# A change to a kernel

A Trainium2 kernel in Tile. Each change is traced through the code before it is run; then its result is given, and at the end why.

## The inputs

From the reference program:

~~~python
D_MODEL = 1024
BATCH = 1
SEQ = 512
DEPTH = 2
DEC_BATCH = 1
DEC_SEQ = 32
PAST_LEN = 512
CHUNK = 64
N_EVEN = (DEPTH + 1) // 2
N_ODD = DEPTH // 2
MIX_WIDTH = D_MODEL
SB_WIDTH = MIX_WIDTH // 2
SB_HEAD_DIM = 64
N_SB_HEADS = SB_WIDTH // SB_HEAD_DIM
SB_SCALE = SB_HEAD_DIM ** -0.5
Q_BLOCK = 128
D_RNN = MIX_WIDTH // 2
N_LRU_BLOCKS = 8
LRU_BLOCK = D_RNN // N_LRU_BLOCKS
CONV_W = 4
LRU_C = 8.0
IN_WIDTH = 3 * SB_WIDTH + 2 * D_RNN
POOL_WINDOWS = (2, 4, 8, 16)
N_POOL_GROUPS = len(POOL_WINDOWS)
POOL_GROUP = D_MODEL // N_POOL_GROUPS
POOL_BUF = max(POOL_WINDOWS) - 1
D_FF = -(-8 * D_MODEL // (3 * 256)) * 256
EPS = 1e-6
kernel_name = "stickbreak_rglru_pool_streaming_step"
_drawn_inputs = setup_inputs
def setup_inputs(seed: int = 0) -> dict:
    key = jax.random.key(seed)
    ks = jax.random.split(key, 32)
    def nrm(k, shape, scale=1.0):
        return jax.random.normal(k, shape, jnp.float32) * scale
    a0 = jax.random.uniform(ks[14], (N_EVEN, D_RNN), jnp.float32, minval=0.9, maxval=0.999) ** (1.0 / LRU_C)
    return {
        "x_prompt": nrm(ks[0], (BATCH, SEQ, D_MODEL)),
        "x_sample": nrm(ks[1], (DEC_BATCH, DEC_SEQ, D_MODEL)),
        "cache_sb_k": nrm(ks[2], (N_EVEN, DEC_BATCH, PAST_LEN, N_SB_HEADS, SB_HEAD_DIM)),
        "cache_sb_v": nrm(ks[3], (N_EVEN, DEC_BATCH, PAST_LEN, N_SB_HEADS, SB_HEAD_DIM)),
        "state_lru_h": nrm(ks[4], (N_EVEN, DEC_BATCH, D_RNN), 0.5),
        "state_lru_conv": nrm(ks[5], (N_EVEN, DEC_BATCH, CONV_W - 1, D_RNN)),
        "state_pool": nrm(ks[6], (N_ODD, DEC_BATCH, POOL_BUF, D_MODEL)),
        "hyb_w_in": nrm(ks[7], (N_EVEN, D_MODEL, IN_WIDTH), D_MODEL ** -0.5),
        "hyb_conv_w": nrm(ks[8], (N_EVEN, CONV_W, D_RNN), CONV_W ** -0.5),
        "hyb_conv_b": nrm(ks[9], (N_EVEN, D_RNN), 0.01),
        "hyb_rg_w": nrm(ks[10], (N_EVEN, N_LRU_BLOCKS, LRU_BLOCK, LRU_BLOCK), LRU_BLOCK ** -0.5),
        "hyb_rg_b": nrm(ks[11], (N_EVEN, D_RNN), 0.01),
        "hyb_ig_w": nrm(ks[12], (N_EVEN, N_LRU_BLOCKS, LRU_BLOCK, LRU_BLOCK), LRU_BLOCK ** -0.5),
        "hyb_ig_b": nrm(ks[13], (N_EVEN, D_RNN), 0.01),
        "hyb_lambda": jnp.log(a0) - jnp.log1p(-a0),
        "hyb_w_out": nrm(ks[15], (N_EVEN, MIX_WIDTH, D_MODEL), MIX_WIDTH ** -0.5),
        "pool_w": nrm(ks[16], (N_ODD, N_POOL_GROUPS, POOL_GROUP, POOL_GROUP), POOL_GROUP ** -0.5),
        "pool_scale": 1.0 + nrm(ks[17], (N_ODD, D_MODEL), 0.1),
        "norm_mix": 1.0 + nrm(ks[18], (DEPTH, D_MODEL), 0.1),
        "norm_ffn": 1.0 + nrm(ks[19], (DEPTH, D_MODEL), 0.1),
        "ffn_gate": nrm(ks[20], (DEPTH, D_MODEL, D_FF), D_MODEL ** -0.5),
        "ffn_up": nrm(ks[21], (DEPTH, D_MODEL, D_FF), D_MODEL ** -0.5),
        "ffn_down": nrm(ks[22], (DEPTH, D_FF, D_MODEL), D_FF ** -0.5),
        "norm_final": 1.0 + nrm(ks[23], (D_MODEL,), 0.1),
    }
def setup_inputs(seed=0):
    import zlib
    import numpy as np
    out = dict(_drawn_inputs(seed))
    spreads = {}
    factors = {'hyb_rg_b': 8.0, 'hyb_ig_b': 8.0}
    for name, (base, spread) in spreads.items():
        noise = np.random.default_rng([zlib.crc32(name.encode()), seed]).standard_normal(out[name].shape)
        drawn = base * np.exp(spread * noise) if base else spread * noise
        out[name] = __import__('jax').numpy.asarray(drawn.astype(out[name].dtype))
    for name, factor in factors.items():
        out[name] = (out[name] * factor).astype(out[name].dtype)
    return out
~~~

## The kernel

This version passes the check below. Parts that the changes do not touch are left out, as marked.

~~~python
import math
from contextlib import ExitStack
import concourse.bass as bass
import concourse.tile as tile
from concourse import mybir
from concourse.masks import make_identity
from concourse._compat import with_exitstack
F32 = mybir.dt.float32
F32R = mybir.dt.float32r
AF = mybir.ActivationFunctionType
ALU = mybir.AluOpType
P = 128
NS, NP = 32, 512
T = NS + NP
HN = T // 2
HALVES = ((0, slice(0, HN)), (1, slice(HN, T)))
LAST = (slice(0, NS + 256), slice(NS + 256, T))
D = 1024
KD = D // P
NH, DH = 8, 64
DR = 512
DFF = 2816
EPS = 1e-6
LT = 547
WINDOWS = (2, 4, 8, 16)
@with_exitstack
def kernel_body(
    ctx: ExitStack,
    tc: tile.TileContext,
    x_prompt, x_sample, cache_k, cache_v, st_h, st_conv, st_pool,
# ... lines 31 to 33 left out
):
    nc = tc.nc
    ve, ac, gp, pe = nc.vector, nc.scalar, nc.gpsimd, nc.tensor
    cst = ctx.enter_context(tc.tile_pool(name="cst", bufs=1))
    big = ctx.enter_context(tc.tile_pool(name="big", bufs=1))
    s2 = ctx.enter_context(tc.tile_pool(name="s2", bufs=2))
# ... lines 40 to 42 left out
    def opened(name, side, bufs=1):
# ... lines 44 to 47 left out
    hg, hp = opened("hp", "right")
    wg, wp = opened("wp", "right", 3)
    uid = [0]
    def nm(s):
        uid[0] += 1
        return f"{s}_{uid[0]}"
    def accp():
        return pacc.tile([P, 2, 512], F32, tag="acc", name=nm("acc"))
    def small(t="sm"):
        return psm.tile([P, 512], F32, tag=t, name=nm(t))
    turn = {"sA": 0, "sB": 0}
    def scr(t):
        i = turn[t] % 3 + 3 * (t == "sB")
        turn[t] += 1
        return sl.tile([P, 1024], F32, tag=f"w{i}", name=nm(t))
    rr = lambda ap: ap.bitcast(F32R)
    def half(ap):
        return ap.rearrange("p (a b) -> p a b", a=2)
    nosync = mybir.DependencyInfo(mybir.DependencyClass.NoSync, mybir.DependencyReason.DATA)
    phases = [[], []]
    def phase(table):
        ins = ac.preload_act_table_set(table).ins
        for p in phases[1]:
            tc.add_manual_dep(ins, p.name, nosync, reason="table")
        phases[0], phases[1] = [ins], []
    def act(*a, **k):
        i = ac.activation(*a, **k).ins
        for p in phases[0]:
            tc.add_manual_dep(i, p.name, nosync, reason="table")
# ... lines 77 to 88 stand in the diff
    make_identity(nc, ident)
    ones = cst.tile([P, P], F32, name="ones")
    gp.memset(ones, 1.0)
    eps = cst.tile([P, 1], F32, name="eps")
    gp.memset(eps, EPS)
    vec = cst.tile([96, P], F32, name="vec")
    flat = lambda a, r: a.rearrange(r, p=P)
    for r0, n, src in (
        (0, 16, flat(norm_mix, "l (k p) -> (l k) p")),
        (16, 16, flat(norm_ffn, "l (k p) -> (l k) p")),
        (32, 8, flat(norm_final, "(k p) -> k p")),
# ... lines 100 to 103 left out
        (72, 4, flat(ig_b[0], "(k p) -> k p")),
        (76, 4, flat(lam[0], "(k p) -> k p")),
        (80, 4, flat(st_h[0, 0], "(k p) -> k p")),
        (84, 12, flat(st_conv[0, 0], "i (k p) -> (i k) p")),
    ):
        gp.dma_start(vec[r0 : r0 + n], src)
    m01 = cst.tile([P, NS], F32, name="m01")
    gp.memset(m01, 1.0)
    for j in range(4):
        gp.affine_select(m01[32 * j : 32 * j + 32], m01[32 * j : 32 * j + 32], pattern=[[-1, NS]],
                         compare_op=ALU.is_gt, fill=0.0, base=0, channel_multiplier=1)
# ... lines 115 to 123 stand in the diff
        raw = wp.tile([P, 8, P], F32, tag="raw", name=nm("raw"))
        nc.sync.dma_start(raw[:, :nk], src.rearrange("(k p) m -> p k m", p=P))
        hi = wp.tile([P, 8, P], F32R, tag="whi", name=nm("whi"))
        ac.activation(hi[:, :nk], raw[:, :nk], AF.Copy)
        lo = wp.tile([P, 8, P], F32R, tag="wlo", name=nm("wlo"))
        ve.tensor_tensor(lo[:, :nk], raw[:, :nk], hi[:, :nk].bitcast(F32), op=ALU.subtract)
        return hi, lo
    def mm3(ps, w, wi, xh, xl, first, last, parts):
        wh, wl = w
        seq = [(wh, xh), (wh, xl), (wl, xh)]
        for j, (a, b) in enumerate(seq):
            for h, s in parts:
                pe.matmul(ps[:, h, : s.stop - s.start], lhsT=a[:, wi, :], rhs=b[:, s],
                          start=first and j == 0, stop=last and j == 2)
    def gemm_steps(ps, src, xh, xl, order=None, parts=HALVES):
# ... lines 139 to 141 left out
        def one(pos, j, i):
            if j == 0:
                w[0] = load_w(src[pos * P : (pos + step) * P, :], step)
            mm3(ps, w[0], i, xh[pos + i], xl[pos + i], pos + j == 0, pos + j == n - 1, parts)
        return [lambda a=(pos, j, i): one(*a)
                for pos in range(0, n, step) for j, i in enumerate(order or range(step))]
    def gemm(*a, **k):
        for f in gemm_steps(*a, **k):
            f()
    x = big.tile([P, KD, T], F32, name="x")
    def finish_rs(ss, parts):
        rt = s2.tile([P, 8], F32, tag="rt", name=nm("rt"), bufs=1)
        for r, c0, c1 in parts:
            act(rt[r, c0:c1], ss[r, c0:c1], AF.Sqrt, bias=eps[r], scale=1.0 / D)
            ve.reciprocal(rt[r, c0:c1], rt[r, c0:c1])
        return rt
    def spread(r, rt, ts):
        pb = small(), small()
        for t, s in enumerate(ts):
            n = s.stop - s.start
            o = pb[0][:, P * t : P * t + n] if t < 4 else pb[1][:, :n]
            pe.transpose(o, rt[:n, t : t + 1].to_broadcast([n, P]), ident[:n, :n])
        ac.activation(r[:, ts[0].start : ts[3].stop], pb[0], AF.Copy)
        ac.activation(r[:, ts[4]], pb[1][:, : ts[4].stop - ts[4].start], AF.Copy)
    class Norm:
        def __init__(self, gcol):
            self.gcol = gcol
            self.xh, self.xl = [], []
            self.acc = s2.tile([P, T + NS], F32, tag="nacc", name=nm("nacc"), bufs=1)[:, :T]
        def square(self, k):
            if k == 0:
                ac.activation(self.acc, x[:, k], AF.Square)
            else:
                t = s2.tile([P, T + NS], F32, tag="nsq", name=nm("nsq"), bufs=1)[:, :T]
                ac.activation(t, x[:, k], AF.Square)
                ve.tensor_add(self.acc, self.acc, t)
        def tiles(self, k):
            return [lp.tile([P, T], F32R, tag=f"x{p}{k}", name=nm("x" + p)) for p in "hl"]
        def split(self, k, f=None):
            g = col(self.gcol + k)
            h, l = self.tiles(k)
            (f or ac.activation)(h, x[:, k], AF.Copy, scale=g)
            ve.scalar_tensor_tensor(l, x[:, k], g, h.bitcast(F32), op0=ALU.mult, op1=ALU.subtract)
            self.xh.append(h)
            self.xl.append(l)
        def add(self, k):
            self.split(k)
            self.square(k)
        def rs_tok(self, parts):
            phase("sqrt_and_others")
            pr = small()
            sl = []
            for r0, c, a in parts:
                o = (slice(r0, r0 + a.shape[1]), c, c + 1)
                pe.matmul(pr[o[0], c : c + 1], lhsT=a, rhs=ones[:, 0:1], start=True, stop=True)
                sl.append(o)
            return finish_rs(pr, [(slice(0, P), 0, 4)] + sl[4:])
        def rs(self):
            r = self.r = s2.tile([P, T], F32, tag="rs", name=nm("rs"), bufs=1)
            ts = [slice(P * t, min(T, P * (t + 1))) for t in range(5)]
            rt = self.rs_tok([(0, t, self.acc[:, s]) for t, s in enumerate(ts)])
            return lambda: spread(r, rt, ts)
    class Norm2(Norm):
        def tiles(self, k):
            b = fb(k, "xs")
            return rr(b[:, :T]), rr(b[:, T:])
    class Forms(Norm):
# ... lines 209 to 212 left out
        def tmp(self, i):
            b = hp.tile([P, T], F32, tag=f"h{'hl'[i % 2]}{self.t0 + i // 2}", name=nm("tmp"))
            return b[:, :HN], b[:, HN:]
# ... lines 216 to 225 left out
        def put(self, n, j, src, scale=None):
            h, l = [t[:, j] for t in self.form(n)]
            if scale is None:
                ac.activation(h, src, AF.Copy)
                ve.tensor_tensor(l, src, h.bitcast(F32), op=ALU.subtract)
            else:
                ac.activation(h, src, AF.Copy, scale=scale)
                ve.scalar_tensor_tensor(l, src, scale, h.bitcast(F32), op0=ALU.mult, op1=ALU.subtract)
        def add(self, k):
            j, g = k % 4, col(self.gcol + k)
            x0, x1 = x[:, k, :HN], x[:, k, HN:]
            if k < 4:
# ... lines 238 to 241 left out
                ve.tensor_tensor(d, x0, x1, op=ALU.subtract)
                self.put("n1", j, d, g)
            else:
                d, g0 = self.d[j], col(self.gcol + j)
                (t, q), (r, _) = self.tmp(2 + 2 * (j % 3)), self.tmp(3 + 2 * (j % 3))
                ac.activation(t, x1, AF.Copy, scale=g)
                ve.scalar_tensor_tensor(q, d, g0, t, op0=ALU.mult, op1=ALU.add)
                self.put("n2", j, q, -1.0)
                self.put("b21", j, x0, g)
                ve.scalar_tensor_tensor(r, x[:, j, HN:], g0, t, op0=ALU.mult, op1=ALU.subtract)
                self.put("t3", j, r, -1.0)
                ve.scalar_tensor_tensor(q, x0, g, q, op0=ALU.mult, op1=ALU.subtract)
# ... lines 254 to 256 left out
    class LateForms(Forms):
        def block(self, k, h):
# ... lines 259 to 263 left out
            return [t[:, HN * (j % 2) : HN * (j % 2 + 1)] for t in self.f["b12", j - j % 2]]
        def tmp2(self, i):
            return [hp.tile([P, T], F32R if i > 3 else F32, tag=f"h{p}{i}", name=nm("tmp")) for p in "hl"]
        def add(self, k, at):
            gk, (j, i) = col(self.gcol + k), (k % 4, k % 4 // 2)
            bs = [(x[:, k, s], *self.block(k, h)) for h, s in HALVES]
            for src, h, _ in bs:
                ac.activation(h, src, AF.Copy, scale=gk)
            sq = self.acc if k == 0 else hp.tile([P, T], F32, tag=f"h{'hl'[k % 2]}0", name=nm("nsq"))
            ac.activation(sq, x[:, k], AF.Square)
            def low():
                for src, h, l in bs:
                    ve.scalar_tensor_tensor(l, src, gk, h.bitcast(F32), op0=ALU.mult, op1=ALU.subtract)
# ... lines 277 to 283 left out
            if k < 4:
                h, l = [b[:, j] for b in self.form("n1")]
                at(1, lambda: ve.tensor_tensor(d, x[:, k, :HN], x[:, k, HN:], op=ALU.subtract))
                at(2, lambda: ac.activation(h, d, AF.Copy, scale=gk))
                at(3, lambda: ve.scalar_tensor_tensor(l, d, gk, h.bitcast(F32), op0=ALU.mult, op1=ALU.subtract))
            else:
                at(1, lambda: ac.activation(t, x[:, k, HN:], AF.Copy, scale=gk))
        def sum(self, n, i, at):
            g = lambda k: col(self.gcol + k)
            d, t, q = [b[i] for b in (self.d, self.t, self.q)]
            o = d if n == "t3" else q
            h, l = [b[:, 2 * i : 2 * i + 2] for b in self.form(n)]
            def value():
                for j in range(2):
                    k = 2 * i + j
                    if n == "n2":
                        ve.scalar_tensor_tensor(q[:, j], d[:, j], g(k), t[:, j], op0=ALU.mult, op1=ALU.add)
                    elif n == "t3":
                        ve.scalar_tensor_tensor(d[:, j], x[:, k, HN:], g(k), t[:, j], op0=ALU.mult, op1=ALU.subtract)
                    else:
                        ve.scalar_tensor_tensor(q[:, j], x[:, 4 + k, :HN], g(4 + k), q[:, j], op0=ALU.mult, op1=ALU.subtract)
# ... lines 305 to 339 stand in the diff
        gp.memset(t, 0.0)
        wv = src[0].rearrange("(c two) i o -> two i c o", two=2)
        gp.dma_start(t[0:64, :, 0:64], wv[0])
        gp.dma_start(t[64:128, :, 64:128], wv[1])
    sp = cst.tile([P, 4], F32, name="sp")
    lq_ = cst.tile([P, 4], F32, name="lq_")
    ly = cst.tile([P, 4], F32, name="ly")
    ly2 = cst.tile([P, 4], F32, name="ly2")
    lam4 = cols[:, 76:80]
    phase("exp_and_others")
    ac.activation(lq_, lam4, AF.Abs)
    act(lq_, lq_, AF.Exp, scale=-1.0)
    ve.tensor_scalar(ly, lq_, 2.0, None, op0=ALU.add)
# ... lines 353 to 355 left out
    ve.tensor_scalar(lq_, ly2, 1.0 / 17, 1.0 / 15, op0=ALU.mult, op1=ALU.add)
    for n in (13, 11, 9, 7, 5, 3, 1):
        ve.tensor_mul(lq_, lq_, ly2)
        ve.tensor_scalar(lq_, lq_, 1.0 / n, None, op0=ALU.add)
    ve.tensor_mul(lq_, lq_, ly)
    ve.tensor_scalar(ly2, lam4, -1.0, 0.0, op0=ALU.mult, op1=ALU.max)
    ve.scalar_tensor_tensor(sp, lq_, 2.0, ly2, op0=ALU.mult, op1=ALU.add)
    spm4 = cst.tile([P, 4], F32, name="spm4")
    ve.tensor_scalar(spm4, sp, -4.0, None, op0=ALU.mult)
    sp2 = cst.tile([P, 4], F32, name="sp2")
    ve.tensor_scalar(sp2, sp, 2.0, None, op0=ALU.mult)
# ... lines 367 to 382 stand in the diff
            ve.scalar_tensor_tensor(Y[:, :LT], U[:, i : i + LT], col(48 + 4 * i + c), Y[:, :LT],
# ... lines 384 to 389 stand in the diff
            for s, e in ((0, 274), (274, LT)):
                pg = small("z" if s else "sm")
                pe.matmul(pg[:, : e - s], lhsT=bd[:, c, :], rhs=Y[:, s:e], start=True, stop=True)
                act(dst[:, s:e], pg[:, : e - s], AF.Tanh, bias=gb[:, gi + c : gi + c + 1], scale=0.5)
        ve.scalar_tensor_tensor(ti[:, :LT], ti[:, :LT], 1.0, Y[:, :LT], op0=ALU.add, op1=ALU.mult)
# ... lines 395 to 414 stand in the diff
            pe.transpose(pst[:8, P * c : P * (c + 1)], stt[:, c, :], ident)
        sto = s2.tile([P, 512], F32, tag="wt", name="sto")
        ve.tensor_copy(sto[:8], pst[:8])
        gp.dma_start(h_p[0], sto[0:1])
# ... lines 419 to 428 stand in the diff
    kcT = []
    def cached_k(p):
        pk = small()
        for t in range(4):
            o = 512 * (t % 2) + P * p
            pe.transpose(pk[:, P * t : P * (t + 1)], kraw[t // 2][:, o : o + P], ident)
# ... lines 435 to 442 stand in the diff
    def stick(w, f):
        n = w.shape[1]
        r = f[:, ::-1]
        ve.tensor_tensor_scan(r, r, r, 1.0, op0=ALU.mult, op1=ALU.min)
        ve.tensor_mul(w[:, : n - 1], w[:, : n - 1], f[:, 1:n])
    def unit_z(p, i):
        N = P * (i + 1)
        wt, ft = scr("sA"), scr("sB")
        for r in range(2):
            s = slice(64 * r, 64 * r + 64)
            zp = small("z")
            if i:
                (qh, ql), (kh, kl) = parts["q", p], parts["k", p]
                for j, (a, b) in enumerate(((qh, kh), (ql, kh), (qh, kl))):
# ... lines 457 to 460 left out
            act(f, zp[:, :N], AF.Sigmoid, scale=-1.0)
# ... lines 462 to 467 left out
    def unit_t(p, i, r):
        N = P * (i + 1)
        pw = small()
        for j in range(i + 1):
            pe.transpose(pw[:, P * j : P * (j + 1)], wts[p, i][:, r * N + P * j : r * N + P * (j + 1)], ident)
        wt = s2.tile([P, 512], F32, tag="wt", name=nm("wt"))
        ac.activation(wt[:, :N], pw[:, :N], AF.Copy)
        wts[p, i, r] = wt
    def unit_o(p, i):
        po = small()
# ... lines 478 to 481 left out
        d = slice(NS + P * i, NS + P * (i + 1))
        ac.activation(mh[p][:, d], po[:, :P], AF.Copy)
        ve.tensor_tensor(ml[p][:, d], po[:, :P], mh[p][:, d].bitcast(F32), op=ALU.subtract)
    wts = {}
    def k_tok(p):
        pk = small()
        for t in range(4):
            pe.transpose(pk[:, P * t : P * (t + 1)], kT[p][:, NS + P * t : NS + P * (t + 1)], ident)
        ko = big.tile([P, 512], F32, tag="ko", name=nm("ko"))
        ac.activation(ko, pk, AF.Copy)
        nc.sync.dma_start(k_p[0, 0].rearrange("(t p) h d -> p t (h d)", p=P)[:, :, P * p : P * (p + 1)],
                          ko.rearrange("p (t c) -> p t c", t=4))
    def k_smp(p):
        pk = small()
        pe.transpose(pk[:NS, :P], kT[p][:, 0:NS], ident)
        ks = big.tile([P, 512], F32, tag="ko", name=nm("ks"))
        ac.activation(ks[:NS, :P], pk[:NS, :P], AF.Copy)
        nc.sync.dma_start(k_s[0, 0].rearrange("t h d -> t (h d)")[:, P * p : P * (p + 1)], ks[:NS, :P])
    def v_tok(p):
        pk = small()
        for t in range(4):
            pe.transpose(pk[:, P * t : P * (t + 1)], vT[p][:, NS + P * t : NS + P * (t + 1)], ident)
        ac.activation(vtm[:, :, P * p : P * (p + 1)], pk.rearrange("p (t c) -> p t c", t=4), AF.Copy)
    def v_smp(p):
        pk = small()
        pe.transpose(pk[:NS, :P], vT[p][:, 0:NS], ident)
        ac.activation(vsm[:, P * p : P * (p + 1)], pk[:NS, :P], AF.Copy)
# ... lines 509 to 519 stand in the diff
        def q_out(ps):
            q = hp.tile([P, T], F32, tag=f"hh{8 + p}", name=nm("q"))
            ve.scalar_tensor_tensor(half(q[:, :T]), ps[:, :, :HN], DH ** -0.5, rsv, op0=ALU.mult, op1=ALU.mult)
            qT.append(q)
            split_in("q", p, q)
        def k_out(ps):
            k = hp.tile([P, T], F32, tag=f"hl{8 + p}", name=nm("k"))
            ve.tensor_mul(half(k[:, :T]), ps[:, :, :HN], rsv)
            kT.append(k)
# ... lines 529 to 535 stand in the diff
    def steps(src, xh, xl, out, **k):
        ps = []
        def first(f):
            ps.append(accp())
            fs.extend(gemm_steps(ps[0], src, xh, xl, **k))
        fs = []
        def go(j):
            if j == 0:
                first(None)
            fs[j]()
            if j == KD - 1:
                out(ps[0])
        return [lambda j=j: go(j) for j in range(KD)]
# ... lines 549 to 551 left out
    at = big.tile([P, P], F32, tag="at", name="at")
    def sample_z(r):
        s = slice(64 * r, 64 * r + 64)
        zp, zq = small("z"), small("z")
        for p in range(4):
            o = slice(32 * p, 32 * p + 32)
# ... lines 558 to 560 left out
        z, f = [scr(t)[:, :T] for t in ("sA", "sB")]
        for t, sg in ((f, -1.0), (z, 1.0)):
            act(t[:, 0:512], zp, AF.Sigmoid, scale=sg)
            act(t[:, 512:T], zq[:, :NS], AF.Sigmoid, scale=sg)
# ... lines 565 to 568 left out
    def sample_t(r, new):
        z = wts["s", r]
        pw = small()
        wt = s2.tile([P, 512], F32, tag="wt", name=nm("wt"))
        if new:
            pe.transpose(pw[:NS, :P], z[:, 512:T], ident)
            ac.activation(wt[:NS, :P], pw[:NS, :P], AF.Copy)
        else:
            for j in range(4):
                pe.transpose(pw[:, P * j : P * (j + 1)], z[:, P * j : P * (j + 1)], ident)
            ac.activation(wt, pw, AF.Copy)
        wts["s", r, new] = wt
    def sample_o(r):
        wt, wn = wts["s", r, 0], wts["s", r, 1]
        po = small()
# ... lines 584 to 588 left out
        for p in range(4):
            o = slice(32 * p, 32 * p + 32)
            ve.tensor_copy(at[o, 64 * r : 64 * r + 64], po[o, 64 * p : 64 * p + 64])
    def sample_out():
        pt = small()
        pe.transpose(pt[:, :P], at, ident)
        for p in range(4):
            ac.activation(mh[p][:, 0:NS], pt[:, NS * p : NS * (p + 1)], AF.Copy)
        for p in range(4):
            ve.tensor_tensor(ml[p][:, 0:NS], pt[:, NS * p : NS * (p + 1)], mh[p][:, 0:NS].bitcast(F32), op=ALU.subtract)
    def gate(c):
        def out(ps):
            g = hp.tile([P, T], F32, tag=f"hh{4 + c}", name=nm("G"))
            ve.tensor_mul(half(g), ps[:, :, :HN], rsv)
            t = s2.tile([P, T], F32, tag=("nacc", "nsq")[c % 2], name=nm("gt"), bufs=1)
            ac.activation(t, g, AF.Square, scale=0.044715 ** 0.5)
            ve.scalar_tensor_tensor(t, t, 1.0, g, op0=ALU.add, op1=ALU.mult)
            act(t, t, AF.Tanh, scale=(2.0 / math.pi) ** 0.5)
            ve.scalar_tensor_tensor(t, t, 1.0, g, op0=ALU.add, op1=ALU.mult)
            ve.scalar_tensor_tensor(t, t, 0.5, H[c], op0=ALU.mult, op1=ALU.mult)
            h = hp.tile([P, T], F32R, tag=f"hh{4 + c}", name=nm("mh"))
            l = hp.tile([P, T], F32R, tag=f"hl{4 + c}", name=nm("ml"))
            ac.activation(h, t, AF.Copy)
            ve.tensor_tensor(l, t, h.bitcast(F32), op=ALU.subtract)
            mh.append(h)
            ml.append(l)
        return steps(W0[:, 2048 + P * c : 2048 + P * (c + 1)], n0.xh, n0.xl, out)
    def add_x(ps, m):
        ve.tensor_add(half(x[:, m]), half(x[:, m]), ps[:, :, :HN])
    n1 = []
    def mix_out(m):
        def out(ps):
            add_x(ps, m)
# ... lines 622 to 633 stand in the diff
    free = 0
    for z, t, fs, a in sorted(us, key=lambda u: u[0]):
        t = max(z + 8, t, free)
        free = t + 3
        small_ones += [(z, fs[0], *a), (t, fs[1], *a, 0), (t + 1, fs[1], *a, 1), (free, fs[2], *a)]
# ... lines 639 to 645 stand in the diff
                g(*a)
    assert not small_ones
    v_out()
    lg.__exit__(None, None, None)
    lp2 = ctx.enter_context(tc.tile_pool(name="lp2", bufs=1, side="left", reuse_waits="tile"))
    def fb(i, n):
        return lp2.tile([P, 2176 if i == 12 else 1088], F32, tag=f"fb{i}", name=nm(n))
    spare, held = list(range(6)), {}
    def slot(n, dt=F32):
        i = spare.pop(0)
        t = (sl if i < 6 else sl2).tile([P, 1024], dt, tag=f"w{i}", name=nm(n))
        held[id(t)] = t, i
        return t
    def give(*ts):
        for t in ts:
            spare.append(held.pop(id(t))[1])
    v = lambda ap: ap.rearrange("p (u k m) -> p u k m", u=2, k=4)
    PAIRS = DFF // P // 2
    class Steps:
        def __init__(self):
            self.now, self.todo = 0, []
        def later(self, n, f):
            self.todo.append((self.now + n, f))
# ... lines 669 to 680 left out
    class Supply:
        def __init__(self, l, plain=False):
            self.l, self.raw, self.w, self.start = l, {}, {}, None
            self.ops = []
            for fp in range(PAIRS):
                self.base = 22 * fp - (6 if plain else 8) * bool(fp)
# ... lines 687 to 694 left out
        def rows(self, fp, at):
            fs, hs = self.due(fp)
            for (t0, t1), (f, h) in zip(at, [(f, h) for h in hs for f in fs[::2]]):
# ... lines 698 to 700 left out
                self.split(t1, (f // 2, h), (f // 2, h))
        def row(self, f, h):
            return [t.rearrange("p (i c) -> p i c", i=2)[:, f % 2] for t in self.need((f // 2, h))]
        def op(self, at, cost, f):
            self.ops.append((self.base + at, cost, f))
# ... lines 706 to 710 left out
        def split(self, at, n, *drop):
            def go():
                hi, lo, raw = slot(f"h{n[0]}", F32R), slot(f"l{n[0]}", F32R), self.raw[n]
                ac.activation(hi, raw, AF.Copy)
                ve.tensor_tensor(lo, raw, hi.bitcast(F32), op=ALU.subtract)
                self.w[n] = hi, lo
                give(*[self.raw.pop(d) for d in drop])
            self.op(at, 2, go)
        def blocks(self, at, n, *which):
            def go(t):
                for b, (f, kh) in enumerate(which):
                    for u, src in enumerate((ffn_gate, ffn_up)):
                        w = src[self.l][512 * kh : 512 * (kh + 1), P * f : P * (f + 1)].rearrange("(k p) m -> p k m", p=P)
                        if b:
                            gp.dma_start(v(t)[:, u], w, accum_op=ALU.add)
# ... lines 726 to 728 left out
        def add(self, at, n, a, b, *drop):
# ... lines 730 to 734 left out
        def pair(self, fp):
# ... lines 736 to 739 left out
            self.split(-11, n("a11"))
            self.split(-9, n("t1"))
            self.add(-8, n("t2"), n("t1"), n("a11"), n("t1"), n("a11"))
            self.blocks(-6, n("t3"), (f1, 0), (f0, 0))
            self.rows(fp, ((-4, 2), (-3, 3)))
            self.split(0, n("t2"))
            self.blocks(0, n("a12"), (f0, 1))
            self.blocks(2, n("a22"), (f1, 1))
            self.split(4, n("t3"), n("t3"))
            self.split(6, n("a12"))
            self.add(7, n("t4"), n("t2"), n("a12"), n("t2"), n("a12"))
            self.split(8, n("a22"), n("a22"))
            self.split(10, n("t4"), n("t4"))
        def plain(self, fp):
            for j, (t0, t1) in enumerate(((-20, -12), (-18, -10), (-9, -5), (-8, -4))):
                n = f"a{j // 2 + 1}{j % 2 + 1}", fp
                self.blocks(t0, n, (2 * fp + j // 2, j % 2))
                self.split(t1, n, n)
# ... lines 758 to 770 left out
    n1.append(Forms(16, 8))
    n1[0].add(0)
    n1[0].add(1)
    for m in range(2, KD):
# ... lines 775 to 778 left out
    hp = ctx.enter_context(tc.tile_pool(name="hp2", bufs=1, side="right", reuse_waits="tile"))
# ... lines 780 to 786 left out
    def hidden(n, t, f, hid):
        a, b = [hp.tile([P, T], F32R, tag=f"h{p}{f % 6}", name=nm("h" + p)) for p in "hl"]
        def low():
            ve.tensor_tensor(b, t, a.bitcast(F32), op=ALU.subtract)
            hid[f] = a, b
        beat.later(n, lambda: ac.activation(a, t, AF.Copy))
        beat.later(n + 1, low)
    def plain(sup, nin, hid):
        s, out = [sc.tile([P, 2 * T], F32, tag=t, bufs=1, name=nm(t)).rearrange("p (f c) -> p f c", f=2) for t in "su"]
        acc = {}
        def mm(i, us, k, bank=None):
            for u in us:
                n = f"a{i + 1}{k // 4 + 1}", 0
                wh, wl = [v(w)[:, u, k % 4] for w in sup.need(n)]
                for h in range(2):
                    if k == 0:
                        acc[i, u, h] = bank()[:, :HN]
                    bh, bl = nin.block(k, h)
                    for j, (a, b) in enumerate(((wh, bh), (wh, bl), (wl, bh))):
                        pe.matmul(acc[i, u, h], lhsT=a, rhs=b, start=k == 0 and j == 0, stop=k == KD - 1 and j == 2,
# ... lines 807 to 809 left out
        def gate_out(i):
            for h, c in HALVES:
# ... lines 812 to 814 left out
        def up_out(i):
            for h, c in HALVES:
# ... lines 817 to 819 left out
    def strassen(sup, nin, fp, hid):
        st = {}
        def product(i, u):
            if i == 0 and u == 0:
                st["s"], st["u"] = [sc.tile([P, 2 * T], F32, tag=t, bufs=1, name=nm(t)).rearrange("p (f c) -> p f c", f=2) for t in "su"]
            if i == 0:
                st["abc", u] = [sc.tile([P, HN], F32, tag=t, name=nm(t)) for t in "abc"]
            bank = "XZXXYXZ"[i]
            first = i in (0, 1, 4)
            if first:
                st[bank, u] = (small("z") if bank == "Z" else one("xy"))[:, :HN]
            o = st[bank, u]
            a, b = ORDER[i]
            (wh, wl), (bh, bl) = [v(w) for w in sup.need((a, fp))], nin.form(b)
            beat.tick(sup)
            mms = [m for k in range(4) for m in ((wh[:, u, k], bh[:, k]), (wh[:, u, k], bl[:, k]))]
            mms += [(wl[:, u, k], bh[:, k]) for k in range(4)]
            for n, (lt, r) in enumerate(mms):
# ... lines 838 to 840 left out
            pa, pb, pc = st["abc", u]
            s, out = st["s"], st["u" if u else "s"]
            h0, h1 = slice(0, HN), slice(HN, T)
            def gate(j):
                ve.tensor_mul(s[:, j, h1], s[:, j, h1], nin.r[:, h1])
                beat.later(1, lambda: act(s[:, j], s[:, j], AF.Silu))
                beat.later(2 if j else 1, lambda: ve.tensor_mul(s[:, j], s[:, j], nin.r))
            if i == 0:
                ac.activation(pa, o, AF.Copy)
            elif i == 2:
                ac.activation(pb, o, AF.Copy)
            elif i == 3:
                ac.activation(pc, o, AF.Copy)
                Z = st["Z", u]
                beat.later(1, lambda: ve.scalar_tensor_tensor(out[:, 1, h1], Z, -1.0, pc, op0=ALU.mult, op1=ALU.subtract))
            elif i == 4:
                ve.tensor_tensor(out[:, 0, h0], o, pa, op=ALU.add)
                if not u:
                    beat.later(1, lambda: ve.tensor_mul(s[:, 0, h0], s[:, 0, h0], nin.r[:, h0]))
            elif i == 5 and u == 0:
                ve.scalar_tensor_tensor(s[:, 1, h0], o, -1.0, nin.r[:, h0], op0=ALU.mult, op1=ALU.mult)
                gate(1)
            elif i == 5:
                def up():
                    ve.scalar_tensor_tensor(out[:, 1, h0], o, -1.0, s[:, 1, h0], op0=ALU.mult, op1=ALU.mult)
# ... lines 866 to 868 left out
            elif i == 6 and u == 0:
                ve.tensor_tensor(s[:, 0, h1], o, pb, op=ALU.add)
                gate(0)
            elif i == 6:
                ve.tensor_tensor(out[:, 0, h1], o, pb, op=ALU.add)
# ... lines 874 to 876 left out
    def ffn(sup, nin, after=None, mid={}, last=None, first=None):
        hid = {} if first is None else first
        def down(fp):
            fs, hs = sup.due(fp)
            def bank(m, hf, s):
# ... lines 882 to 884 left out
                c = slice(P * (m % 4), P * (m % 4 + 1))
                ps = small()[:, :HN]
                for i, f in enumerate(fs):
                    (wh, wl), (a, b) = sup.row(f, m // 4), hid[f]
                    for j, (lt, r) in enumerate(((wh, a), (wh, b), (wl, a))):
                        pe.matmul(ps, lhsT=lt[:, c], rhs=r[:, s], start=i == 0 and j == 0,
                                  stop=i == len(fs) - 1 and j == 2)
                xs = x[:, m, s]
                ve.tensor_add(xs, xs, ps)
# ... lines 894 to 896 left out
            return [lambda a=(m, hf, s): bank(*a) for h in hs for m in range(4 * h, 4 * h + 4) for hf, s in HALVES] if fs else []
        def last_down():
            fs, _ = sup.due(PAIRS)
            groups = [(0, 1)] + [(m,) for m in range(2, KD)]
            for ms in groups:
                ps = {(m, h): one("ps")[:, :HN] for m in ms for h in range(2)}
                for i, f in enumerate(fs):
                    for (m, h), o in ps.items():
# ... lines 905 to 939 left out
    TS = [(NS, P)] + [(NS + P - 15 + BW * t, P) for t in range(3)] + [(T - NL - 15, NL + 15), (0, NS)]
# ... lines 941 to 984 left out
    hist = big.tile([P, P], F32, tag="at", name="hist")[:, :120].rearrange("p (k t) -> p k t", k=KD)
# ... lines 986 to 1021 left out
    with tc.manual_schedule(engines=queues):
# ... lines 1023 to 1086 left out
    with tc.manual_schedule(engines=queues):
# ... lines 1088 to 1102 left out
        rt = n2.rs_tok([(0, j, a2[:, c : c + n]) for j, (c, n) in enumerate(TS)] + [(0, 6, na30)])
# ... lines 1104 to 1149 left out
    def final(sup, hid):
# ... lines 1151 to 1165 left out
        def add(t, fs, stop):
# ... lines 1167 to 1200 left out
    with tc.manual_schedule(engines=queues):
# ... lines 1202 to 1214 left out
def kernel(**inputs):
# ... lines 1216 to 1222 left out
    for name in _INS:
        a = _np.ascontiguousarray(inputs[name])
        arrays[f"in_{name}_dram"] = a
        args.append(nc.dram_tensor(f"in_{name}_dram", a.shape, _mybir.dt.from_np(a.dtype), kind="ExternalInput").ap())
    for i, (shape, dtype) in enumerate(_OUTS):
        dt = _mybir.dt.from_np(_np.dtype(dtype))
        args.append(nc.dram_tensor(f"out_{i}_dram", shape, dt, kind="ExternalOutput").ap())
# ... lines 1230 to 1233 left out
~~~

## The check

Each version is built for the chip and then run in the instruction-level simulator with its race detector on. The run must end, and the outputs must be finite and agree with the reference within bounds. A version can fail by a data race, a semaphore race, a deadlock, NaN or inf, wrong values, a read of memory that it has not written, or a refusal by the build. The simulator fills memory that was never written with NaN and refuses most reads of bytes that still belong to an earlier tile. Tile gives a tile its slot at its first write; tiles of one tag take their slots in the order in which the code first writes them, while other ready work may be reordered; a deadlock over slots is found when the kernel is built.

## Change 1, to the kernel above

~~~diff
--- before.py
+++ after.py
@@ -77,12 +77,13 @@
         phases[1].append(i)
     W0 = w_in[0]
     xin = []
-    for t in range(4):
-        xt = scr(("sA", "sA", "sA", "sB", "sB")[t])
-        nc.sync.dma_start(xt, x_prompt[0, P * t : P * (t + 1), :])
-        xin.append(xt)
     xsin = scr("sB")
     nc.sync.dma_start(xsin[:NS], x_sample[0])
+    def load_x(t):
+        xin.append(scr("sB" if t == 3 else "sA"))
+        nc.sync.dma_start(xin[t], x_prompt[0, P * t : P * (t + 1), :])
+    load_x(0)
+    load_x(1)
     gvec = cst.tile([KD, P], F32, name="gvec")
     ac.dma_start(gvec, norm_mix[0].rearrange("(k p) -> k p", p=P))
     ident = cst.tile([P, P], F32, name="ident")
@@ -115,9 +116,6 @@
     mone = cst.tile([P, NS], F32, name="mone")
     gp.tensor_scalar(mone, m01, -1.0, 1.0, op0=ALU.mult, op1=ALU.add)
     cols0 = cst.tile([P, KD], F32, name="cols0")
-    pc = small()
-    pe.transpose(pc[:, :KD], gvec, ident[:KD, :KD])
-    ve.tensor_copy(cols0, pc[:, :KD])
     cols = cst.tile([P, 96], F32, name="cols")
     col = lambda i: cols[:, i : i + 1] if i >= KD else cols0[:, i : i + 1]
     def load_w(src, nk):
@@ -305,35 +303,74 @@
             at(0, value)
             at(1, lambda: ac.activation(h, o, AF.Copy, scale=-1.0))
             at(2, lambda: ve.scalar_tensor_tensor(l, o, -1.0, h.bitcast(F32), op0=ALU.mult, op1=ALU.subtract))
-    warm = accp()
-    for i in range(6):
-        pe.matmul(warm[:, 0, :P], lhsT=ones, rhs=ones, start=True, stop=True)
     n0 = Norm(0)
-    for t in range(4):
+    for k in range(KD):
+        h, l = n0.tiles(k)
+        n0.xh.append(h)
+        n0.xl.append(l)
+    def turned(t, tags):
         for h in range(2):
-            px = small(("sm", "z")[h])
+            px = small(tags[h])
             for k in range(4):
                 pe.transpose(px[:, P * k : P * (k + 1)], xin[t][:, P * (4 * h + k) : P * (4 * h + k + 1)], ident)
             ve.tensor_copy(x[:, 4 * h : 4 * h + 4, NS + P * t : NS + P * (t + 1)], px.rearrange("p (k s) -> p k s", k=4))
-    pxs = small()
-    for k in range(KD):
-        pe.transpose(pxs[:, NS * k : NS * (k + 1)], xsin[:NS, P * k : P * (k + 1)], ident[:NS, :NS])
-    ve.tensor_copy(x[:, :, 0:NS], pxs[:, : NS * KD].rearrange("p (k s) -> p k s", k=KD))
-    for k in range(KD):
-        n0.split(k, act)
-    pc = small()
-    pe.transpose(pc[:, :96], vec, ident[:96, :96])
-    ve.tensor_copy(cols, pc[:, :96])
+    def split0(s):
+        for k in range(KD):
+            h, l = n0.xh[k][:, s], n0.xl[k][:, s]
+            act(h, x[:, k, s], AF.Copy, scale=col(k))
+            ve.scalar_tensor_tensor(l, x[:, k, s], col(k), h.bitcast(F32), op0=ALU.mult, op1=ALU.subtract)
     junk = scr("sB")
     ss = cst.tile([P, 8], F32, name="ss")
-    for t in range(4):
-        ac.activation(junk, xin[t], AF.Square, accum_out=ss[:, t : t + 1])
-    ac.activation(junk[:NS], xsin[:NS], AF.Square, accum_out=ss[:NS, 4:5])
-    phase("sqrt_and_others")
-    rt = finish_rs(ss, [(slice(0, P), 0, 4), (slice(0, NS), 4, 5)])
     rs = s2.tile([P, T], F32, tag="rs", name="rs0", bufs=1)
-    spread(rs, rt, [slice(NS + P * t, NS + P * (t + 1)) for t in range(4)] + [slice(0, NS)])
     rsv = half(rs)
+    U0 = W0[:, 1536 : 1536 + DR]
+    pe_order = tc.manual_schedule(engines={mybir.EngineType.PE})
+    with pe_order:
+        pu = [accp(), accp()]
+        for i in range(6):
+            pe.matmul(pu[0][:, 0, :P], lhsT=ones, rhs=ones, start=True, stop=True)
+        pc = small()
+        pe.transpose(pc[:, :KD], gvec, ident[:KD, :KD])
+        ve.tensor_copy(cols0, pc[:, :KD])
+        pxs = small()
+        for k in range(KD):
+            pe.transpose(pxs[:, NS * k : NS * (k + 1)], xsin[:NS, P * k : P * (k + 1)], ident[:NS, :NS])
+        ve.tensor_copy(x[:, :, 0:NS], pxs[:, : NS * KD].rearrange("p (k s) -> p k s", k=KD))
+        turned(0, ("sm", "z"))
+        turned(1, ("sm", "z"))
+        wu = [load_w(U0[:, :P], 8)]
+        split0(HALVES[0][1])
+        zs = small("z"), small("z")
+        ub = [[p[:, h] for h in range(2)] for p in pu] + [zs]
+        def half_u(c, h, ks=range(KD)):
+            (wh, wl), s = wu[c], HALVES[h][1]
+            for k in ks:
+                for j, (a, b) in enumerate(((wh, n0.xh), (wh, n0.xl), (wl, n0.xh))):
+                    pe.matmul(ub[c][h][:, :HN], lhsT=a[:, k, :], rhs=b[k][:, s],
+                              start=k == 0 and j == 0, stop=k == KD - 1 and j == 2)
+        load_x(2)
+        half_u(0, 0)
+        turned(2, ("sm", "sm"))
+        wu.append(load_w(U0[:, P : 2 * P], 8))
+        load_x(3)
+        half_u(1, 0)
+        turned(3, ("sm", "sm"))
+        wu.append(load_w(U0[:, 2 * P : 3 * P], 8))
+        half_u(2, 0)
+        for t in range(4):
+            ac.activation(junk, xin[t], AF.Square, accum_out=ss[:, t : t + 1])
+        ac.activation(junk[:NS], xsin[:NS], AF.Square, accum_out=ss[:NS, 4:5])
+        split0(HALVES[1][1])
+        half_u(0, 1)
+        half_u(1, 1)
+        pc = small()
+        pe.transpose(pc[:, :96], vec, ident[:96, :96])
+        ve.tensor_copy(cols, pc[:, :96])
+        phase("sqrt_and_others")
+        rt = finish_rs(ss, [(slice(0, P), 0, 4), (slice(0, NS), 4, 5)])
+        half_u(2, 1, range(4))
+        spread(rs, rt, [slice(NS + P * t, NS + P * (t + 1)) for t in range(4)] + [slice(0, NS)])
+        half_u(2, 1, range(4, KD))
     kcs = [lp.tile([P, 512], F32, tag=f"kc{i}", name=nm("kc")) for i in range(2)]
     bdr, bdi = [t.rearrange("p (c o) -> p c o", c=4) for t in kcs]
     for t, src in ((bdr, rg_w), (bdi, ig_w)):
@@ -367,16 +404,14 @@
     gb = cst.tile([P, 8], F32, name="gb")
     ve.tensor_scalar(gb, cols[:, 68:76], 0.5, None, op0=ALU.mult)
     stt = cst.tile([P, 4, 8], F32, name="stt")
-    H, lru = [], []
-    for c in range(4):
-        ps = accp()
-        gemm(ps, W0[:, 1536 + P * c : 1536 + P * (c + 1)], n0.xh, n0.xl)
+    H, lru, convd = [], {}, {}
+    def lru_conv(c, ps):
         U = scr("sA")
         ve.tensor_copy(U[:, 0:3], cols[:, 84 + c : 96 : 4])
         gp.memset(U[:, 35:38], 0.0)
-        ve.tensor_mul(U[:, 3:35], ps[:, 0, 0:NS], rs[:, 0:NS])
-        ve.tensor_mul(U[:, 38 : 38 + HN - NS], ps[:, 0, NS:HN], rs[:, NS:HN])
-        ve.tensor_mul(U[:, 38 + HN - NS : 550], ps[:, 1, :HN], rs[:, HN:])
+        ve.tensor_mul(U[:, 3:35], ps[0][:, 0:NS], rs[:, 0:NS])
+        ve.tensor_mul(U[:, 38 : 38 + HN - NS], ps[0][:, NS:HN], rs[:, NS:HN])
+        ve.tensor_mul(U[:, 38 + HN - NS : 550], ps[1][:, :HN], rs[:, HN:])
         Y = scr("sB")
         ve.tensor_scalar(Y[:, :LT], U[:, 0:LT], col(48 + c), col(64 + c), op0=ALU.mult, op1=ALU.add)
         for i in range(1, 4):
@@ -384,6 +419,9 @@
                                     op0=ALU.mult, op1=ALU.add)
         gp.tensor_copy(stt[:, c, 2:5], U[:, 547:550])
         gp.tensor_copy(stt[:, c, 5:8], U[:, 32:35])
+        convd[c] = Y
+    def lru_gates(c):
+        Y = convd[c]
         tr = hp.tile([P, 548], F32, tag=f"hh{4 + c}", name=nm("tr"))
         ti = hp.tile([P, 548], F32, tag=f"hl{c}", name=nm("ti"))
         for bd, dst, gi in ((bdr, tr, 0), (bdi, ti, 4)):
@@ -395,20 +433,30 @@
         a = hp.tile([P, 548], F32, tag=f"hh{c}", name=nm("a"))
         act(a[:, :LT], tr[:, :LT], AF.Exp, bias=spm4[:, c : c + 1], scale=spm4[:, c : c + 1])
         act(tr[:, :LT], tr[:, :LT], AF.Tanh, bias=sp2[:, c : c + 1], scale=sp2[:, c : c + 1])
-        lru.append((a, tr, ti))
-    phase("sqrt_and_others")
-    for c in range(4):
+        lru[c] = (a, tr, ti)
+    def lru_roots():
+        phase("sqrt_and_others")
+        for c in range(4):
+            a, tr, ti = lru[c]
+            act(tr[:, :LT], tr[:, :LT], AF.Sqrt, scale=0.25)
+        phase("sigmoid_and_others")
+    for c in range(3):
+        lru_conv(c, ub[c])
+    mark = []
+    def behind(i):
+        tc.add_manual_dep(i.ins, mark[-1].ins.name, nosync, reason="order")
+    def lru_in(c):
         a, tr, ti = lru[c]
-        act(tr[:, :LT], tr[:, :LT], AF.Sqrt, scale=0.25)
-        ve.scalar_tensor_tensor(tr[:, :LT], a[:, :LT], 1.0, tr[:, :LT], op0=ALU.add, op1=ALU.mult)
+        behind(ve.scalar_tensor_tensor(tr[:, :LT], a[:, :LT], 1.0, tr[:, :LT], op0=ALU.add, op1=ALU.mult))
         gp.tensor_mul(ti[:, :LT], ti[:, :LT], tr[:, :LT])
+    def lru_scan(c):
+        a, tr, ti = lru[c]
         h = hp.tile([P, T], F32, tag=f"hl{4 + c}", name=nm("H"))
-        ve.tensor_tensor_scan(h[:, 0:NS], a[:, 0:NS], ti[:, 0:NS], col(80 + c), op0=ALU.mult, op1=ALU.add)
+        behind(ve.tensor_tensor_scan(h[:, 0:NS], a[:, 0:NS], ti[:, 0:NS], col(80 + c), op0=ALU.mult, op1=ALU.add))
         ve.tensor_tensor_scan(h[:, NS:], a[:, 35:LT], ti[:, 35:LT], 0.0, op0=ALU.mult, op1=ALU.add)
         gp.tensor_copy(stt[:, c, 0:1], h[:, T - 1 : T])
         gp.tensor_copy(stt[:, c, 1:2], h[:, NS - 1 : NS])
         H.append(h)
-    phase("sigmoid_and_others")
     def states_out():
         pst = small()
         for c in range(4):
@@ -419,10 +467,12 @@
         gp.dma_start(h_s[0], sto[1:2])
         gp.dma_start(c_p[0, 0], sto[2:5])
         gp.dma_start(c_s[0, 0], sto[5:8])
-    kraw = [scr("sA"), scr("sB")]
-    for t in range(4):
-        nc.sync.dma_start(kraw[t // 2][:, 512 * (t % 2) : 512 * (t % 2 + 1)],
-                          cache_k[0, 0, P * t : P * (t + 1)].rearrange("t h d -> t (h d)"))
+    kraw = []
+    def load_k():
+        kraw.extend((scr("sA"), scr("sB")))
+        for t in range(4):
+            nc.sync.dma_start(kraw[t // 2][:, 512 * (t % 2) : 512 * (t % 2 + 1)],
+                              cache_k[0, 0, P * t : P * (t + 1)].rearrange("t h d -> t (h d)"))
     vc = [lp.tile([P, 512], F32, tag=f"vc{t}", name=nm("vc")) for t in range(4)]
     for t in range(4):
         nc.sync.dma_start(vc[t], cache_v[0, 0, P * t : P * (t + 1)].rearrange("t h d -> t (h d)"))
@@ -435,8 +485,10 @@
         kc = lp.tile([P, 512], F32, tag=f"kc{p}", name=nm("kc"))
         ac.activation(kc, pk, AF.Copy)
         kcT.append(kc)
-    mh = [hp.tile([P, T], F32R, tag=f"hh{p}", name=nm("mh")) for p in range(4)]
-    ml = [hp.tile([P, T], F32R, tag=f"hl{p}", name=nm("ml")) for p in range(4)]
+    mh, ml = [], []
+    def mixed(p):
+        mh.append(hp.tile([P, T], F32R, tag=f"hh{p}", name=nm("mh")))
+        ml.append(hp.tile([P, T], F32R, tag=f"hl{p}", name=nm("ml")))
     vtm = lp.tile([P, 2048], F32, tag="vtm", name="vtm").rearrange("p (t c) -> p t c", t=4)
     vsm = lp.tile([NS, 512], F32, tag="vsm", name="vsm")
     qT, kT = [], []
@@ -509,11 +561,11 @@
     vT = []
     parts = {}
     def split_in(name, p, t):
-        i = 4 if name == "q" else 6
+        i = (4 if name == "q" else 6) if p else (10 if name == "q" else 11)
         h = hp.tile([P, 512], F32R, tag=f"hh{i}", name=nm(name + "h"))
-        l = hp.tile([P, 512], F32R, tag=f"hh{i + 1}", name=nm(name + "l"))
+        l = hp.tile([P, 512], F32R, tag=f"hh{i + 1}" if p else f"hl{i}", name=nm(name + "l"))
         ac.activation(h, t[:, NS:T], AF.Copy)
-        ve.tensor_tensor(l, t[:, NS:T], h.bitcast(F32), op=ALU.subtract)
+        mark.append(ve.tensor_tensor(l, t[:, NS:T], h.bitcast(F32), op=ALU.subtract))
         parts[name, p] = h, l
     def qkv(p):
         pq, pk, pv = accp, accp, accp
@@ -529,7 +581,7 @@
             split_in("k", p, k)
         def v_out(ps):
             v = s2.tile([P, T], F32, tag=("nacc", "nsq")[p % 2], name=nm("v"), bufs=1)
-            ve.tensor_mul(half(v[:, :T]), ps[:, :, :HN], rsv)
+            mark.append(ve.tensor_mul(half(v[:, :T]), ps[:, :, :HN], rsv))
             vT.append(v)
         return [f for j, out in enumerate((q_out, k_out, v_out))
                 for f in steps(W0[:, 512 * j + P * p : 512 * j + P * (p + 1)], n0.xh, n0.xl, out)]
@@ -622,12 +674,17 @@
             if m > 1:
                 n1[0].add(m)
         return steps(w_out[0][:, P * m : P * (m + 1)], mh, ml, out, order=(4, 5, 6, 0, 1, 2, 7, 3))
-    main = [f for p in range(4) for f in qkv(p)] + [f for c in range(4) for f in gate(c)]
+    GATES_AT = (1, 7, 12, 17)
+    main = steps(U0[:, 3 * P :], n0.xh, n0.xl, lambda ps: lru_conv(3, [ps[:, h] for h in range(2)]))
+    main += [f for p in range(4) for f in qkv(p)] + [f for c in range(4) for f in gate(c)]
     main += [f for pair in zip(mix_out(0), mix_out(1)) for f in pair]
-    small_ones = [(4 + 2 * p, cached_k, p) for p in range(4)] + [(20, states_out)]
+    small_ones = [(GATES_AT[c], lru_gates, c) for c in range(4)] + [(GATES_AT[3] + 1, lru_roots), (GATES_AT[3], load_k)]
+    small_ones += [(GATES_AT[3] + 8 + 2 * p, cached_k, p) for p in range(4)] + [(45, states_out)]
+    small_ones += [(20 + 8 * c, lru_in, c) for c in range(4)] + [(28 + 8 * c, lru_scan, c) for c in range(4)]
+    small_ones += [(24 * p + 24, mixed, p) for p in range(4)]
     us = []
     for p in range(4):
-        at_k, at_v = 24 * p + 15 + 3, 24 * p + 23 + 3
+        at_k, at_v = 24 * p + (18 if p else 22), 24 * p + 23 + 3
         small_ones += [(at_k, k_tok, p), (at_k + 2, k_smp, p), (at_v, v_tok, p), (at_v + 3, v_smp, p)]
         us += [(at_k + 1 + 5 * i, at_v + 2, (unit_z, unit_t, unit_o), (p, i)) for i in range(4)]
     us += [(110 + 6 * r, 0, (sample_z, sample_t, sample_o), (r,)) for r in range(2)]
@@ -639,7 +696,7 @@
     small_ones += [(free + 4, sample_out)]
     small_ones.sort(key=lambda e: e[0])
     with tc.manual_schedule(engines={mybir.EngineType.PE}):
-        for n, f in enumerate(main):
+        for n, f in enumerate(main, -KD):
             f()
             while small_ones and small_ones[0][0] <= n:
                 _, g, *a = small_ones.pop(0)
~~~

### Trace

1. The diff, hunk by hunk.
 - Loads: `xsin` now draws its slot first, and `load_x(t)` draws the `xin` slots on demand (tags w0..w5).
 - `cols0`: its transpose moves into a PE-ordered block.
 - Prologue: conv products c=0..2 go to `pu[0]`, `pu[1]` and two "z" tiles. Token halves are split separately, and the `rs` work is interleaved.
 - LRU: split into `lru_conv`, `lru_gates`, `lru_roots`, `lru_in`, `lru_scan`. `behind` adds an ordering edge to `mark[-1]`.
 - `load_k` and `mixed` become deferred functions.
 - `split_in` changes tags for p=0 only (hh10/hl10, hh11/hl11) and appends to `mark`. `v_out` appends too.
 - Schedule: `main` gains eight steps, numbered from -8; `small_ones` gains the LRU entries.

2. Scratch slots. sA: xin0..2 take w0, w1, w2; sB: xsin w3, junk w4, xin3 w5. Then U0..U2 take w0..w2 and Y0..Y2 take w3..w5. U3 takes w0 and Y3 takes w3; kraw takes w1 and w4. Each first write follows the previous holder in first-write order.

3. Does Y3 in w3 block on Y0? `lru_conv(3, …)` is traced at n=-1, while `lru_gates(0)`, the last reader of Y0, is traced at n=1. Y3's `tensor_scalar` must therefore wait for later-written work. PE order there is U3's matmuls, two q steps, then the gate matmuls on Y0. The gates need `bdr`, Y0, hh4 and hl0, none of which comes from Y3. The accumulator of c=3 is read into U3 (w0, freed by conv 0), not into Y3. No manual edge ties `lru_gates(0)` behind Y3, and VectorE is not listed in `engines={mybir.EngineType.PE}`. Other ready work can pass, so this closes.

4. Prologue coverage. `HALVES[0]` is columns 0..271. `pxs` writes 0..31, `turned(0)` 32..159 and `turned(1)` 160..287, all before `split0(HALVES[0][1])`. The second half, 272..543, is split after `turned(2)` (288..415) and `turned(3)` (416..543). `col(k)` for k<8 reads `cols0`, copied before the first split. Every first read here has a writer.

5. PSUM groups. `half_u(0,0)` and `half_u(0,1)` use `pu[0][:, 0]` and `pu[0][:, 1]`, each 512 fp32, a whole 2 KiB bank. As the Trainium skill states on the has_written bits, a first matmul clears its own bank only, so the open groups do not erase one another. The warm matmuls write bank `pu[0][:, 0]` and are then overwritten by `start=k == 0 and j == 0`. `zs` holds two "z" tiles; `sample_z` also holds two at once, so two slots exist. During that time `turned(2)` and `turned(3)` use only "sm". The first gate needing "z" follows `lru_conv(2)`.

6. Weights. `wu` holds three sets in `wp`, opened with 3. The next `load_w` is for c=3, after `half_u(0,1)` has used wu[0] for the last time.

7. kc and kraw. `bdr` and `bdi` (kc0, kc1) are last read at n=17 by `lru_gates(3)`; `cached_k(0)` first writes kc0 at 25. kraw is read by `cached_k` at 25, 27, 29 and 31. `unit_z` at 23, 28 and 33 takes w2/w5, w0/w3 and w1/w4, so kraw's slots are wanted only at 33, after 31.

8. The hp tags need step times. `steps` calls `out` at j=7, and `main` is numbered from -8. Conv 3 ends at n=-1; q0, k0, v0 end at 7, 15, 23; q1, k1, v1 end at 31, 39, 47. For p=0 the splits use hh10, hl10, hh11, hl11, next wanted by q of p=2 at 55, k of p=2 at 63, q of p=3 at 79 and k of p=3 at 87. The last p=0 `unit_z` is at 38, so these are free in time.

9. For p=1 the splits use hh4, hh5 (q, n=31) and hh6, hh7 (k, n=39). `tr` of chunk c sits in `f"hh{4 + c}"`. Its last accesses are in `lru_in(c)`, at 20+8c: 20, 28, 36, 44.
 - hh4: `lru_in(0)` at 20, before 31.
 - hh5: `lru_in(1)` at 28, before 31.
 - hh6: `lru_in(2)` at 36, before 39.
 - hh7: `lru_in(3)` at 44, after 39.
 `opened(name, side, bufs=1)` gives hp one slot per tag, since `opened("hp", "right")` passes no count.

10. Is the hh7 case only a reordering, as with Y3? The low part of k1, `l` in hh7, is written by `ve.tensor_tensor(l, t[:, NS:T], …)` and cannot take its slot until tr of c=3 is released. That release needs `lru_in(3)`: the VectorE `scalar_tensor_tensor` on `tr` and the GpSimd `tensor_mul` reading it. By itself, later-written ready work could run first.

11. The edge decides. `lru_in` wraps its VectorE instruction in `behind`, which makes it follow `mark[-1]`, evaluated when called. `phase` and `act` use the same argument order: the first instruction is held behind the named one. The marks in order are q0 (7), k0 (15), v0 (23), q1 (31), k1 (39), v1 (47). At n=44 the newest is k1, exactly the subtraction that writes hh7.

12. The cycle: the k1 subtraction waits for the slot hh7; the slot waits for tr of c=3 to be released; release waits for `lru_in(3)`; `lru_in(3)` waits by `behind` for the k1 subtraction. Can an entry run earlier than 44? `while small_ones and small_ones[0][0] <= n` forbids it. Can an earlier mark be used? k1 appended at 39, and v1 has not appended. For c=0, 1, 2 the marks are k0, v0 and q1, and q1 waits only for tr of c=0 and c=1, so just c=3 closes a loop.

13. Remaining places. mh[0] in hh0 is first written by `unit_o` at 34, after scan 0 at 28 reads `a`; mh[1] comes much later than scan 1 at 36. `lru_scan` at 28, 36, 44, 52 precedes the gates that read H. Nothing here precedes the cycle.

14. Weighing: the prologue's slots and banks hold, and Y3 resolves by reordering. The hh7 cycle is independent of timing, since both of its edges are in the code on every schedule. The forecast is that slot allocation at build time finds no instruction able to proceed and reports a deadlock.

Verdict before the run: it deadlocks (chance of passing: 5 in 100).

### Result

The version deadlocked.

~~~text
DeadlockException: Deadlock detected!
Tile whi_248_1601 (needed by I-1602, InstActivation from kernel.py::125) is waiting for a slot of tag 'whi' of pool 'wp' (bufs=3); all of that tag's slots are held by whi_178_1187, whi_202_1332, whi_228_1485.
Tile kl_174_1174 (needed by I-1176, InstTensorTensor from kernel.py::568) is waiting for a slot of tag 'hh7' of pool 'hp' (bufs=1); all of that tag's slots are held by tr_108_796.
Tile raw_310_1978 (needed by I-1979, InstDMACopy from kernel.py::123) is waiting for a slot of tag 'raw' of pool 'wp' (bufs=3); all of that tag's slots are held by raw_247_1599, raw_266_1725, raw_290_1862.
If the tiles on a line above must be live at the same time, raise bufs= for their tag or give some of them another tag.
  line 1287, in kernel: with _tile.TileContext(nc, schedule_with_timeline_sim=True) as tc:
~~~

## Trying a fix

Step 12 found it: `kl_174_1174`, written by I-1176, waits for `hh7`, held by `tr_108_796`; `lru_in(3)` at 44 waits behind that write. It must precede 39. Step 13 missed `states_out` at 45, which reads `stt` before `lru_scan(3)` fills it at 52.

~~~diff
--- before.py
+++ after.py
@@ -681,5 +681,5 @@
     small_ones = [(GATES_AT[c], lru_gates, c) for c in range(4)] + [(GATES_AT[3] + 1, lru_roots), (GATES_AT[3], load_k)]
     small_ones += [(GATES_AT[3] + 8 + 2 * p, cached_k, p) for p in range(4)] + [(45, states_out)]
-    small_ones += [(20 + 8 * c, lru_in, c) for c in range(4)] + [(28 + 8 * c, lru_scan, c) for c in range(4)]
+    small_ones += [(20 + 6 * c, lru_in, c) for c in range(4)] + [(28 + 5 * c, lru_scan, c) for c in range(4)]
     small_ones += [(24 * p + 24, mixed, p) for p in range(4)]
     us = []
~~~

`lru_in` runs at 20, 26, 32 and 38, so the last stands behind q1's mark of 31 and frees hh7 without k1. Scans run at 28, 33, 38 and 43, each after its `lru_in`, and all of `stt` is written before `states_out` at 45. No tile or bank is added. Left-out lines and the later wait graph remain the risk, since the deadlock stopped the build before any values were checked. Chance of passing: 80 in 100.

The patched version passed the check.

The run confirms that the build now orders every instruction and the outputs agree; the patched version was not run on a chip. It cures both faults and gives up only the later placing of six of the eight calls. The two moves ran together, so neither is proven alone, and no run failed on `stt`. "It must precede 39" is too strong: an edge behind an earlier mark than k1's would also break the cycle.

## Why change 1 failed

A tile of a bufs=1 tag cannot be written until the last use of the tile before it, so an ordering edge that holds that last use behind the new tile's write closes a cycle. The slot half comes from how Tile gives out slots, the edge half from `behind` in the code.

Before the change, the two loops over c wrote every use of `tr` ahead of the first `split_in`, and no edge held them behind a `split_in` write.

The second fault, which step 13 passed over, has another rule: a read takes the writes that stand before it in program order. `states_out` transposes `stt[:, c, :]`, and columns 0 and 1 of chunk 3 come from `lru_scan(3)`. Before the change the scans stood ahead of `main`, so `states_out` at 20 followed them all. In the failing version it stands at 45 and that scan at 52; the patched version has the scan at 43.

On a chip. The build stops while the instructions are being ordered, so no program exists and nothing reaches a chip.

The trace in hindsight. The forecast was right. Steps 9, 11 and 12 decided it and hold. Step 13 set the scans against the gates that read H, which is true, but missed that `states_out` at 45 reads what the scan at 52 fills; without the deadlock that read would have met memory not yet written. Step 12 gives the marks for chunks 0 to 3 as k0, v0, q1 and k1, and a recount agrees.

Step 11 inferred the argument order of `add_manual_dep` from `phase` and `act`; the result fits that reading. Step 5 took the count of "z" slots from `sample_z`, since the PSUM pool's line is left out. The patched version keeps the prologue, the scratch slots and Y3 in w3 of steps 2 to 8, so those closings stand for this check.

To carry over. When an added ordering edge targets the latest entry of a growing list, work out which instruction that is at each call, and check that this instruction does not itself wait, directly or through other instructions, for a slot that the held-back instruction must release. When calls are moved to later steps, check also that each reader of what they write still comes after them.
